# A change to a kernel

A Trainium2 kernel in raw Bass. Each change is traced through the code before it is run; then its result is given, and at the end why.

## The inputs

From the reference program:

~~~python
D_MODEL = 1024
BATCH = 1
SEQ = 256
DEPTH = 2
CHUNK = 64
Q_BLOCK = 128
N_MIXERS = 3
N_HEADS = 16
HEAD_DIM = D_MODEL // N_HEADS
INNER = N_HEADS * HEAD_DIM
IDX_HEADS = 8
IDX_DIM = 64
TOPK_MAX = 256
DIFF_HEADS = N_HEADS // 2
DIFF_DIM = HEAD_DIM
ROPE_THETA = 10000.0
LN_EPS = 1e-5
RMS_EPS = 1e-5
ALPHA = (2.0 * DEPTH) ** 0.25
BETA = (8.0 * DEPTH) ** -0.25
A_IN = 4 * INNER + IDX_HEADS * IDX_DIM + IDX_HEADS + IDX_DIM
B_IN = 4 * INNER
C_IN = 4 * INNER
N_MEM = 256
GRID_W = 64
EPS = 1e-6
FOURIER_GROUPS = 4
FOURIER_GROUP_DIM = D_MODEL // 8
FOURIER_WIDTH = FOURIER_GROUPS * FOURIER_GROUP_DIM
NA_HEADS = 4
NA_HEAD_DIM = D_MODEL // 8
NA_WIDTH = NA_HEADS * NA_HEAD_DIM
NA_KH = 8
NA_KW = 16
AB_IN_WIDTH = FOURIER_WIDTH + 3 * NA_WIDTH
AB_OUT_WIDTH = FOURIER_WIDTH + NA_WIDTH
CONV_WIDTH = 3
XA_HEADS = 4
XA_HEAD_DIM = D_MODEL // XA_HEADS
D_FF = 2 * D_MODEL
N_EVEN = (DEPTH + 1) // 2
N_ODD = DEPTH // 2
_drawn_inputs = setup_inputs
def setup_inputs(seed=0):
    out = dict(first_inputs(seed))
    for name, value in second_inputs(seed + 1).items():
        if name != "x":
            out[name + "_2"] = value
    return out
def setup_inputs(seed=0):
    import zlib
    import numpy as np
    out = dict(_drawn_inputs(seed))
    spreads = {}
    factors = {'rpb_2': 8.0, 'xa_norm_g_2': 3.354, 'ffn_conv_b_2': 3.534}
    for name, (base, spread) in spreads.items():
        noise = np.random.default_rng([zlib.crc32(name.encode()), seed]).standard_normal(out[name].shape)
        drawn = base * np.exp(spread * noise) if base else spread * noise
        out[name] = __import__('jax').numpy.asarray(drawn.astype(out[name].dtype))
    for name, factor in factors.items():
        out[name] = (out[name] * factor).astype(out[name].dtype)
    return out
~~~

## The kernel

This version passes the check below. Parts that the changes do not touch are left out, as marked.

~~~python
import math
from contextlib import ExitStack
import numpy as np
import concourse.bass as bass
from concourse import mybir
F32 = mybir.dt.float32
F32R = mybir.dt.float32r
ALU = mybir.AluOpType
ACT = mybir.ActivationFunctionType
P = 128
D = 1024
S = 256
KT = D // P
CW = 256
# ... lines 15 to 29 left out
for _name, _n in (("ln_g0", 8), ("ln_g1", 8), ("ln_b0", 8), ("ln_b1", 8), ("mem", 8), ("mix0", 8), ("mix1", 8),
                  ("xa0", 8), ("xa1", 8), ("ffn0", 8), ("ffn1", 8), ("fin", 8), ("conv_c", 24),
# ... lines 32 to 37 left out
for _name, _n in (("ident", 128), ("cos", 256), ("sin", 256), ("adm", 512), ("before", 384), ("beforeneg", 384),
# ... lines 39 to 44 left out
def schedule():
    phases, at, count = {}, 0, {"act": 0, "dve": 0}
    order = []
    def add(name, chunks, reader, outs=None, deep=1):
        nonlocal at
        p = Phase()
        p.name, p.n0, p.n, p.deep, p.reader = name, at, chunks, deep, reader
        p.outs = outs if outs is not None else chunks // deep
        p.base = count[reader]
        p.end = p.base + p.outs
        count[reader] += p.outs
        p.pair = 2 * (len(order) % 2)
        p.before = order[-2] if len(order) >= 2 else None
        at += chunks
        phases[name] = p
        order.append(p)
# ... lines 61 to 81 left out
    for l in "01":
        if l == "1":
            add("cb", 4, "dve")
            add("cc", 4, "dve")
            add("cu", 4, "dve")
# ... lines 87 to 93 left out
        add("fg" + l, 8, "dve")
        add("fd" + l, 8, "dve", deep=2)
    return phases, at
PH, NCHUNK = schedule()
# ... lines 98 to 103 left out
XBASE = bases(*[(u, 4) for u in ("first", "B", "mix0", "xa0", "ffn0", "mix1", "xa1", "ffn1")])
GBASE = bases(("A", 8), ("B", 8), ("ffn0", 8), ("conv", 4), ("ffn1", 8))
YBASE = bases(("A", 8), ("B", 8), ("F", 4), ("N", 4), ("X0", 4), ("ffn0", 8), ("conv", 4), ("X1", 4), ("ffn1", 8))
UBASE = bases(("A", 16), ("N", 4), ("X0", 4), ("X1", 4))
OBASE = bases(("A", 16), ("B", 16), ("F", 4), ("N", 4), ("X0", 4), ("X1", 4))
CBASE = bases(("ffn0", 8), ("conv", 4), ("ffn1", 8))
GEBASE = bases(("ffn0", 8), ("ffn1", 8))
# ... lines 111 to 115 left out
def build(nc, w, xt, memt, vecs, cst, wki, wwi, dft, rpb, out):
    ctx = ExitStack()
    with ctx:
# ... lines 119 to 140 left out
        rb = sb("rb", [P, S])
# ... lines 142 to 151 left out
        def wk(i):
            return work[:, 512 * i:512 * i + 512]
        def wk3(i):
            return wk(i).rearrange("p (a b) -> p a b", a=2)
# ... lines 156 to 158 left out
        def vc(name, j):
            return vec[:, VEC[name] + j:VEC[name] + j + 1]
        def b3(i):
            return bank[i][:, :].rearrange("p (a b) -> p a b", a=2)
# ... lines 163 to 173 left out
        score, selneg = wk3(8), wk3(9)
# ... lines 175 to 180 left out
        w_used = sem("w_used")
        act_evac, dve_evac = sem("act_evac"), sem("dve_evac")
        evac = {"act": act_evac, "dve": dve_evac}
        filled = sem("filled")
        ki_full, wi_full, wi_ready = sem("ki_full"), sem("wi_full"), sem("wi_ready")
        rope_rot, rope_cos, rope_done = sem("rope_rot"), sem("rope_cos"), sem("rope_done")
        is_full, rel_ready, is_added = sem("is_full"), sem("rel_ready"), sem("is_added")
        picked = sem("picked")
        x_hi, x_lo = sem("x_hi"), sem("x_lo")
        sq_ready, acc_done = sem("sq_ready"), sem("acc_done")
        st_full, st_read, st_pow, st_diag = sem("st_full"), sem("st_read"), sem("st_pow"), sem("st_diag")
        bc_full, rb_ready = sem("bc_full"), sem("rb_ready")
        s_full, s_read, e_done, p_ready = sem("s_full"), sem("s_read"), sem("e_done"), sem("p_ready")
        t_full, t_evac, o_full = sem("t_full"), sem("t_evac"), sem("o_full")
        y_hi, g_lo = sem("y_hi"), sem("g_lo")
        z_full, z_abs, z_ln, z_sp = sem("z_full"), sem("z_abs"), sem("z_ln"), sem("z_sp")
        z_masked, z_neg, c_full, z_arg, z_prob = sem("z_masked"), sem("z_neg"), sem("c_full"), sem("z_arg"), sem("z_prob")
        f_full, f_copied = sem("f_full"), sem("f_copied")
        ln_c, ln_g, ln_h = sem("ln_c"), sem("ln_g"), sem("ln_h")
        gate_in, cv_ready, ge_ready, pf_ready = sem("gate_in"), sem("cv_ready"), sem("ge_ready"), sem("pf_ready")
        m_norm, m_hi, m_lo = sem("m_norm"), sem("m_hi"), sem("m_lo")
        bias_ready, zero_ready, padded = sem("bias_ready"), sem("zero_ready"), sem("padded")
        chain_act, chain_dve, chain_pool = sem("chain_act"), sem("chain_dve"), sem("chain_pool")
        fin_ready = sem("fin_ready")
# ... lines 205 to 214 stand in the diff
            def load(n, slot):
                sp.dma_start(raw[:, slot, :, :], w[n]).then_inc(raw_full[slot], 16)
            for n in range(RAW_SLOTS):
                load(n, n)
            rest = NCHUNK - RAW_SLOTS
            with sp.Fori(1, 1 + rest // RAW_SLOTS) as i:
                for c in range(RAW_SLOTS):
                    sp.wait_ge(lo_ready, 2 * RAW_SLOTS * i - 2 * RAW_SLOTS + 2 * c + 2)
                    sp.dma_start(raw[:, c, :, :],
                                 w[bass.ds(RAW_SLOTS * i + c, 1)].rearrange("o p k n -> (o p) k n")
                                 ).then_inc(raw_full[c], 16)
            for n in range(NCHUNK - rest % RAW_SLOTS, NCHUNK):
                sp.wait_ge(lo_ready, 2 * (n - RAW_SLOTS) + 2)
                load(n, n % RAW_SLOTS)
            for c in range(4):
                sp.wait_ge(fin_ready, 2 * c + 2)
                sp.dma_start(out[:, 2 * c:2 * c + 2, :], gt[:, 2 * c:2 * c + 2, :]).then_inc(stored, 16)
            sp.wait_ge(stored, 64)
            sp.wait_ge(m_saved, 32)
        @block.tensor
        def _(pe):
            def enter(p):
                if p.before is not None:
                    pe.wait_ge(evac[p.before.reader], p.before.end)
            def project(name, oh, ol, ready, tok=False, hooks={}, tile0=0):
                p = PH[name]
                enter(p)
                per = 2 * p.deep
                def round_(i, first):
                    for c in range(per):
                        n = per * i + (p.n0 + c)
                        slot = (p.n0 + c) % 2
                        b = b3(p.pair + c // p.deep)
                        k0 = (c % p.deep) * KT
                        if c % p.deep == 0 and not first:
                            pe.wait_ge(evac[p.reader], 2 * i + (p.base + c // p.deep - 1))
                        for j in range(2):
# ... lines 252 to 265 left out
                            if not tok:
                                mm.then_inc(w_used, 1)
                            elif j == 1:
                                mm.then_inc(w_used, 2)
                            if first and (c, j) in hooks:
                                hooks[(c, j)]()
                rounds = p.n // per
                if hooks or p.base < 2:
# ... lines 274 to 302 left out
            def soft_attention(name, heads, score_ops, value_ops, group, p):
                u0 = UBASE[name]
                enter(p)
                def scores(a):
# ... lines 307 to 309 left out
                    for t in range(2):
                        ops = score_ops(a, t)
                        for j, (l, r) in enumerate(ops):
                            mm = pe.matmul(b3(4 + a % 2)[:, t, :], l, r, start=(j == 0), stop=(j == len(ops) - 1))
                    mm.then_inc(s_full, 1)
                def turn(a):
# ... lines 316 to 319 left out
                    pr = wk3((2, 3, 6)[a % 3])
                    for s in range(2):
                        for t in range(2):
                            mm = pe.transpose(b3(6 + a % 2)[:, s, t * P:t * P + P], pr[:, t, s * P:s * P + P], ident)
                    mm.then_inc(t_full, 1)
                def values(a):
# ... lines 326 to 328 left out
                    if a % group == 0 and g >= 2:
                        pe.wait_ge(dve_evac, p.base + g - 1)
                    for o, sl in value_ops(a, p.pair + g % 2):
                        for s in range(2):
                            mm = pe.matmul(o, v[:, s, sl], wk3(4 + a % 2)[:, s, :], start=(s == 0), stop=(s == 1))
# ... lines 334 to 354 left out
            project("qi", xh, xl, x_ready("first"))
# ... lines 356 to 358 left out
            for a in range(IH):
                if a >= 2:
                    pe.wait_ge(rel_ready, a - 1)
                for t in range(2):
                    mm = pe.matmul(b3(4 + a % 2)[:, t, :], qiz[:, a, t * P:t * P + P], ki, start=True, stop=True)
# ... lines 364 to 369 left out
            pe.wait_ge(act_evac, PH["va"].end)
            soft_attention("A", NH, lambda a, t: [(qz[:, a, t * P:t * P + P], kt[:, a // 2, :])],
                           lambda a, b: [(bank[b][HD * (a % 2):HD * (a % 2) + HD, 0:S], slice(HD * a, HD * a + HD))],
                           2, PH["attA"])
# ... lines 374 to 383 left out
            pe.wait_ge(act_evac, PH["vb"].end)
            pb = PH["attB"]
# ... lines 386 to 394 left out
            def z_sums(a):
# ... lines 396 to 398 left out
                b, sp_ = bank[6 + a % 2], wk(4 + a % 2)
# ... lines 400 to 403 left out
            def z_values(a):
                pe.wait_ge(z_prob, a + 1)
                g = a // 2
                if a % 2 == 0 and g >= 2:
                    pe.wait_ge(dve_evac, pb.base + g - 1)
                r = slice(HD * (a % 2), HD * (a % 2) + HD)
                b, pr, cols = bank[pb.pair + g % 2], wk(8 + a % 2), slice(HD * a, HD * a + HD)
# ... lines 411 to 428 left out
            pe.wait_ge(act_evac, PH["zf"].end)
            pe.wait_ge(dft_in, 32)
            pf = PH["fourier"]
# ... lines 432 to 439 left out
            def f_channels(g):
                pe.wait_ge(f_copied, g + 1)
                if g >= 2:
                    pe.wait_ge(dve_evac, pf.base + g - 1)
                b = bank[pf.pair + g % 2]
                pe.matmul(b[:, 0:S], dft_c[:, 0:P], wk(g % 2)[:, 0:S], start=True, stop=False)
                pe.matmul(b[:, 0:S], dft_c[:, P:S], wk(g % 2)[:, S:2 * S], start=False, stop=True).then_inc(o_full, 1)
# ... lines 447 to 451 left out
            pe.wait_ge(dve_evac, PH["kn"].end)
            pe.wait_ge(act_evac, PH["vn"].end)
            pn = PH["attN"]
            soft_attention("N", 4, lambda a, t: [(qz[:, a, t * P:t * P + P], kt[:, a, :])],
                           lambda a, b: [(bank[b][:, 0:S], slice(P * a, P * a + P))], 1, pn)
            project("oab", yh, yl, lambda k: (dve_evac, (pf.base + k if k < 4 else pn.base + k - 4) + 1))
            for l in "01":
                if l == "1":
                    project("cb", xh, xl, x_ready("mix1"), hooks=norm_hooks("mix1"))
                    project("cc", xh, xl, nothing)
                    project("cu", xh, xl, nothing)
                    project("oc", yh, yl, lambda k: (g_lo, GBASE["conv"] + k // 2 + 1) if k % 2 == 0 else None)
# ... lines 464 to 471 left out
                pe.wait_ge(act_evac, PH["vx" + l].end)
                pe.wait_ge(dve_evac, PH["qx" + l].end)
                pa = PH["attX" + l]
                soft_attention("X" + l, 4,
                               lambda a, t: [(qz[:, 2 * a + j, t * P:t * P + P], kt[:, 2 * a + j, :]) for j in range(2)],
                               lambda a, b: [(b3(b)[:, j, :], slice(CW * a + P * j, CW * a + P * j + P)) for j in range(2)],
                               1, pa)
                project("ox" + l, yh, yl,
                        lambda k, pa=pa: (dve_evac, pa.base + k // 2 + 1) if k % 2 == 0 else None)
                project("fu" + l, xh, xl, x_ready("ffn" + l), hooks=norm_hooks("ffn" + l))
                project("fg" + l, xh, xl, nothing)
                project("fd" + l, yh, yl,
                        lambda k, l=l: (g_lo, GBASE["ffn" + l] + k // 2 + 1) if k % 2 == 0 else None)
# ... lines 485 to 487 left out
        def _(act):
            chain = Chain(act, chain_act)
            def hi(h_):
                if h_ >= 2 * NCHUNK:
                    return
                n, j = divmod(h_, 2)
                if j == 0:
                    act.wait_ge(raw_full[n % RAW_SLOTS], 16 * (n // RAW_SLOTS + 1))
                if h_ >= 4:
                    act.wait_ge(w_used, h_ - 3)
                part = slice(j * P, j * P + P)
                act.activation(wh[:, n % 2, :, part], raw[:, n % RAW_SLOTS, :, part], ACT.Copy).then_inc(hi_ready, 1)
            def chunks(name, evacuate=None):
                p = PH[name]
                for c in range(p.n):
                    n = p.n0 + c
                    hi(2 * n + 3)
                    hi(2 * n + 4)
                    if c % p.deep == p.deep - 1 and evacuate is not None:
                        if p.reader == "act":
                            act.wait_ge(w_used, 2 * n + 2)
                        evacuate(c // p.deep, b3(p.pair + c // p.deep % 2))
            def rope_raw(r, src, width):
                if r >= 2:
                    act.wait_ge(rope_done, r - 1)
                act.activation(wk(r % 2)[:, 0:width], src, ACT.Copy).then_inc(act_evac, 1)
            def flat(b):
                return b.rearrange("p a b -> p (a b)")
            def square(stat, c, src):
# ... lines 517 to 519 left out
                act.activation(wk3(10 + c % 2), src, ACT.Square).then_inc(sq_ready, 1)
            def x_high(c, gain):
                for j in range(2):
                    m = 2 * c + j
                    if gain is None:
                        ins = act.activation(xh[:, m, :], h[:, m, :], ACT.Copy)
                    else:
                        ins = act.activation(xh[:, m, :], h[:, m, :], ACT.Copy, scale=vc(gain, m))
                ins.then_inc(x_hi, 1)
            def residual(name, stat, gain):
                p = PH[name]
                for c in range(p.n):
                    n = p.n0 + c
                    hi(2 * n + 3)
                    hi(2 * n + 4)
                    if c % p.deep == p.deep - 1:
                        o = c // p.deep
                        act.wait_ge(dve_evac, p.base + o + 1)
                        if gain is not None:
                            x_high(o, gain)
                        square(stat, o, h[:, 2 * o:2 * o + 2, :])
            def spread(name):
                act.wait_ge(bc_full, STAT[name] + 1)
                act.activation(rb[:, :], bank[5][:, 0:S], ACT.Copy).then_inc(rb_ready, 1)
            def y_high(key, i, dst, src, s_, value):
                act.wait_ge(s_, value)
                act.activation(dst, src, ACT.Copy).then_inc(y_hi, 1)
            def soft_attention(name, heads, p, high, lag):
                u0, ob = UBASE[name], OBASE[name]
                for t in range(heads + lag):
                    if t < heads:
# ... lines 551 to 553 left out
                        for q in range(2):
                            act.wait_ge(s_read, 2 * u + q + 1)
                            act.activation(wk3((2, 3, 6)[t % 3])[:, q, :], wk3(t % 2)[:, q, :], ACT.Exp,
                                           bias=nmax[:, u, q:q + 1], scale=-1.0,
                                           accum_out=esum[:, u, q:q + 1]).then_inc(e_done, 1)
                    if 2 <= t < heads + 2:
# ... lines 560 to 564 left out
                        act.activation(wk(4 + a % 2), bank[6 + a % 2][:, :], ACT.Copy).then_inc(t_evac, 1)
                    high(t)
            def gated_high(key, p, t, lag):
                if t >= lag and (t - lag) % 2 == 0 and (t - lag) // 2 < 8:
                    g = (t - lag) // 2
                    act.wait_ge(dve_evac, p.base + g + 1)
                    act.activation(yh[:, g, :], wk(10 + g % 2)[:, 0:S], ACT.Copy).then_inc(y_hi, 1)
# ... lines 572 to 579 left out
            for h_ in range(3):
                hi(h_)
# ... lines 582 to 585 left out
            for a in range(IH):
# ... lines 587 to 589 left out
                act.activation(wk(6 + a % 2), bank[4 + a % 2][:, :], ACT.Relu, scale=HD ** -0.5).then_inc(rel_ready, 1)
# ... lines 591 to 599 left out
            soft_attention("A", NH, PH["attA"], lambda t: gated_high("A", PH["attA"], t, 5), 5)
            chunks("oa")
            def layer_norm(l, gain, stat):
# ... lines 603 to 607 left out
                for m in range(KT):
                    act.wait_ge(ln_g, 8 * i + m + 1)
                    act.activation(h[:, m, :], h[:, m, :], ACT.Identity, bias=vc("ln_b" + l, m)).then_inc(ln_h, 1)
                    if m % 2:
                        act.wait_ge(ln_h, 8 * i + m + 1)
                        x_high(m // 2, gain)
                        if stat is not None:
# ... lines 615 to 618 left out
            def q_scaled(c, b):
                act.activation(qz[0:HD, 4 * c:4 * c + 4:2, :], b[0:HD], ACT.Copy, scale=HD ** -0.5)
                act.activation(qz[HD:P, 4 * c + 1:4 * c + 4:2, :], b[HD:P], ACT.Copy, scale=HD ** -0.5).then_inc(act_evac, 1)
            chunks("qb", q_scaled)
            act.wait_ge(mem_in, 16)
            memv = work[:, 0:KT * S].rearrange("p (k s) -> p k s", k=KT)
            def kb(c, b):
                k_copy(c, b)
                square("mem", c, memv[:, 2 * c:2 * c + 2, :])
            chunks("kb", kb)
            spread("mem")
            def vb(c, b):
                v_copy(c, b)
                act.wait_ge(m_norm, 2 * c + 2)
                act.activation(yh[:, KT + 2 * c:KT + 2 * c + 2, :], memv[:, 2 * c:2 * c + 2, :], ACT.Copy).then_inc(m_hi, 1)
            chunks("vb", vb)
            chunks("gb", gate)
            act.wait_ge(m_lo, 4)
            act.dma_start(m_scratch[0], yh[:, KT:, :].bitcast(F32).rearrange("p k s -> p (k s)")).then_inc(m_saved, 16)
# ... lines 638 to 643 stand in the diff
                    act.wait_ge(z_full, t + 1)
                    if t >= 2:
                        act.wait_ge(z_sp, t - 1)
                    act.activation(z, bank[4 + t % 2][:, 0:ZW], ACT.Abs).then_inc(z_abs, 1)
                    act.wait_ge(z_abs, t + 1)
                    chain(act.activation(z, z, ACT.Exp, scale=-1.0))
                    act.activation(z, z, ACT.Ln, bias=1.0).then_inc(z_ln, 1)
                if 3 <= t < NH + 3:
                    a = t - 3
                    pr = wk(8 + a % 2)[:, 0:ZW]
                    act.wait_ge(z_arg, a + 1)
                    act.activation(pr, pr, ACT.Exp).then_inc(z_prob, 1)
                gated_high("B", pb, t, 6)
            act.wait_ge(o_full, OBASE["B"] + NH)
            act.dma_start(nabias.rearrange("p h t s -> p (h t s)"), rpb).then_inc(rpb_in, 16)
            act.dma_start(gflat[:, 0:1024], dft[:, 0:1024]).then_inc(dft_in, 16)
            act.dma_start(gflat[:, 1024:1280], dft[:, 1024:1280]).then_inc(dft_in, 16)
            chunks("ob")
            layer_norm("1", "mix0", "mix0")
            def scaled_tokens(dst):
                def f(c, b):
                    act.wait_ge(st_pow, POW["mix0"] + 1)
                    for t in range(2):
                        ins = act.activation(dst[:, t, CW * c:CW * c + CW], b[:, t, :], ACT.Copy, scale=rt[:, t:t + 1])
                    ins.then_inc(act_evac, 1)
# ... lines 669 to 674 left out
            pf = PH["fourier"]
            for g in range(5):
                if g < 4:
                    act.wait_ge(f_full, g + 1)
                    if g >= 2:
                        act.wait_ge(o_full, OBASE["F"] + g - 1)
                    act.activation(wk(g % 2), bank[6 + g % 2][:, :], ACT.Copy).then_inc(f_copied, 1)
                if g >= 1:
                    a = g - 1
                    y_high("F", a, yh[:, a, :], bank[pf.pair + a % 2][:, 0:S], o_full, OBASE["F"] + a + 1)
            def plain_high(name, heads, tiles, first):
                p = PH["att" + name]
                def f(t):
                    if t >= 4:
                        a = t - 4
                        act.wait_ge(o_full, OBASE[name] + a + 1)
                        act.activation(yh[:, first + tiles * a:first + tiles * a + tiles, :],
                                       b3(p.pair + a % 2)[:, 0:tiles, :], ACT.Copy).then_inc(y_hi, 1)
                return f
            soft_attention("N", 4, PH["attN"], plain_high("N", 4, 1, 4), 4)
            residual("oab", "xa0", "xa0")
            def products(key, n, name, gelu):
                def high(c):
# ... lines 698 to 714 stand in the diff
                    act.wait_ge(w_used, 2 * (fd.n0 + fd.n))
                    act.wait_ge(m_saved, 32)
                    act.dma_start(yh[:, KT:, :].bitcast(F32).rearrange("p k s -> p (k s)"), m_scratch[0]).then_inc(m_back, 16)
                    act.dma_start(yl[:, KT:, :].bitcast(F32).rearrange("p k s -> p (k s)"), m_scratch[1]).then_inc(m_back, 16)
                    spread("mix1")
                    chunks("cb")
                    chunks("cc")
                    products("conv", 4, "cu", False)
                    residual("oc", "xa1", "xa1")
                chunks("kx" + l, k_copy)
                chunks("vx" + l, v_copy)
                spread("xa" + l)
                chunks("qx" + l)
                soft_attention("X" + l, 4, PH["attX" + l], plain_high("X" + l, 4, 2, 0), 4)
                residual("ox" + l, "ffn" + l, "ffn" + l)
                spread("ffn" + l)
                chunks("fu" + l)
                products("ffn" + l, 8, "fg" + l, True)
                if l == "0":
# ... lines 734 to 737 left out
        def _(dve):
            chain = Chain(dve, chain_dve)
            def both(*instructions):
                for ins in instructions:
                    chain.n += 1
                    ins.then_inc(chain_dve, 1)
                dve.wait_ge(chain_dve, chain.n)
            def lo(h_):
                if h_ >= 2 * NCHUNK:
                    return
                n, j = divmod(h_, 2)
                dve.wait_ge(hi_ready, h_ + 1)
                part = slice(j * P, j * P + P)
                dve.tensor_tensor(wl[:, n % 2, :, part], raw[:, n % RAW_SLOTS, :, part],
                                  wh[:, n % 2, :, part].bitcast(F32), ALU.subtract).then_inc(lo_ready, 1)
            def chunks(name, evacuate=None, between=None):
                p = PH[name]
                for c in range(p.n):
                    n = p.n0 + c
                    lo(2 * n + 3)
                    lo(2 * n + 4)
                    if c % p.deep == p.deep - 1 and evacuate is not None:
                        dve.wait_ge(w_used, 2 * n + 2)
                        evacuate(c // p.deep, b3(p.pair + c // p.deep % 2))
                    if between is not None:
                        between(c)
            def rotate(r, width):
# ... lines 765 to 768 left out
                for q in range(4):
                    to, frm = slice(32 * q, 32 * q + 32), slice(32 * (q ^ 1), 32 * (q ^ 1) + 32)
                    sines = sinT[frm, :].unsqueeze(1).broadcast_to([32, n, S])
                    ins = dve.tensor_tensor(wk(4 + r % 2)[to, 0:width].rearrange("p (a b) -> p a b", a=n),
                                            wk(r % 2)[frm, 0:width].rearrange("p (a b) -> p a b", a=n),
                                            sines, ALU.mult)
                ins.then_inc(rope_rot, 1)
            def x_low(c, use, gain):
                dve.wait_ge(x_hi, XBASE[use] + c + 1)
                if gain is None:
# ... lines 779 to 781 left out
                for j in range(2):
                    m = 2 * c + j
                    ins = dve.scalar_tensor_tensor(xl[:, m, :], h[:, m, :], vc(gain, m), xh[:, m, :].bitcast(F32),
                                                   ALU.mult, ALU.subtract)
                ins.then_inc(x_lo, 1)
            def diagonal(name, src):
                for t in range(2):
                    dve.tensor_scalar(diag[:, t, :], ident, src[:, t:t + 1], None, ALU.mult).then_inc(st_diag, 1)
            def inverse_rms(name, eps):
                dve.wait_ge(st_full, STAT[name] + 1)
                dve.tensor_scalar(stat[:, :], bank[4][:, 0:2], 1.0 / D, eps, ALU.mult, ALU.add).then_inc(st_read, 1)
                dve.wait_ge(st_pow, POW[name] + 1)
                diagonal(name, rt)
            def residual(name, use, gain, alpha=None):
                p = PH[name]
                for c in range(p.n):
                    n = p.n0 + c
                    lo(2 * n + 3)
                    lo(2 * n + 4)
                    if c % p.deep == p.deep - 1:
                        o = c // p.deep
                        dve.wait_ge(w_used, 2 * n + 2)
                        hc, b = h[:, 2 * o:2 * o + 2, :], b3(p.pair + o % 2)
                        if alpha is None:
                            dve.tensor_tensor(hc, b, hc, ALU.add).then_inc(dve_evac, 1)
                        else:
                            hf = hc.rearrange("p a b -> p (a b)")
                            dve.scalar_tensor_tensor(hf, hf, alpha, bank[p.pair + o % 2][:, :], ALU.mult,
                                                     ALU.add).then_inc(dve_evac, 1)
                        if use is not None and o >= 1:
                            x_low(o - 1, use, gain)
                if use is not None:
                    x_low(3, use, gain)
            def soft_attention(name, heads, bias, scale, extra, lag):
                u0 = UBASE[name]
                for t in range(heads + lag):
                    if t < heads:
# ... lines 819 to 822 left out
                        for q in range(2):
                            dve.tensor_tensor_reduce(wk3(t % 2)[:, q, :], b3(4 + t % 2)[:, q, :], bias(t)[:, q, :],
                                                     -scale, 3.0e38, ALU.add, ALU.min,
                                                     nmax[:, u, q:q + 1]).then_inc(s_read, 1)
                    if 1 <= t < heads + 1:
                        u = u0 + t - 1
                        dve.wait_ge(e_done, 2 * u + 2)
                        chain(dve.reciprocal(erec[:, u, :], esum[:, u, :]))
                        pr = wk3((2, 3, 6)[(t - 1) % 3])
                        for q in range(2):
                            dve.tensor_scalar(pr[:, q, :], pr[:, q, :], erec[:, u, q:q + 1], None,
                                              ALU.mult).then_inc(p_ready, 1)
                    extra(t)
            def gated(key, p, lag):
                def f(t):
                    if t >= lag and (t - lag) % 2 == 0 and (t - lag) // 2 < 8:
                        g = (t - lag) // 2
                        dve.wait_ge(o_full, OBASE[key] + 2 * g + 2)
                        if g >= 2:
                            dve.wait_ge(g_lo, GBASE[key] + g - 1)
                        dve.tensor_tensor(wk(10 + g % 2)[:, 0:S], bank[p.pair + g % 2][:, 0:S], gt[:, g, :],
                                          ALU.mult).then_inc(dve_evac, 1)
                return f
            def plain_low(name, tiles, first):
                p = PH["att" + name]
                def f(t):
                    if t >= 4:
                        a = t - 4
                        m = slice(first + tiles * a, first + tiles * a + tiles)
                        dve.wait_ge(y_hi, YBASE[name] + a + 1)
                        dve.tensor_tensor(yl[:, m, :], b3(p.pair + a % 2)[:, 0:tiles, :], yh[:, m, :].bitcast(F32),
                                          ALU.subtract).then_inc(dve_evac, 1)
                return f
            for c in range(4):
                x_low(c, "first", None)
            for h_ in range(3):
                lo(h_)
# ... lines 860 to 862 left out
            dve.tensor_scalar(wi[:, :, :].rearrange("p a b -> p (a b)"), bank[4][:, 0:2 * IH], IH ** -0.5, None,
                              ALU.mult).then_inc(wi_ready, 1)
# ... lines 865 to 867 left out
            for a in range(IH):
                dve.wait_ge(rel_ready, a + 1)
                for t in range(2):
                    if a >= 1:
                        dve.wait_ge(is_added, 2 * a - 1 + t)
                    dve.scalar_tensor_tensor(score[:, t, :], wk3(6 + a % 2)[:, t, :], wi[:, t, a:a + 1],
                                             (score if a else adm)[:, t, :], ALU.mult, ALU.add).then_inc(is_added, 1)
            dve.wait_ge(is_added, 2 * IH)
            chunks("ka", lambda c, b: rotate(7 + c, 2 * S))
            def pick(c):
                both(*[dve.max(top8[:, t, :], score[:, t, :]) for t in range(2)])
                both(*[dve.match_replace(score[:, t, :], top8[:, t, :], score[:, t, :], TAKEN) for t in range(2)])
# ... lines 880 to 882 left out
            chain(dve.tensor_scalar(selneg, score, 0.5 * TAKEN, NEG, ALU.is_gt, ALU.mult))
            soft_attention("A", NH, lambda a: selneg, HD ** -0.5, gated("A", PH["attA"], 5), 5)
            def layer_norm(l, use, gain):
                i = int(l)
                dve.wait_ge(st_full, STAT["mean" + l] + 1)
                chain(dve.tensor_scalar(stat[:, :], bank[4][:, 0:2], 1.0 / D, None, ALU.mult))
                diagonal("mean" + l, stat)
                dve.wait_ge(bc_full, STAT["mean" + l] + 1)
                for c in range(4):
                    hc = h[:, 2 * c:2 * c + 2, :]
                    dve.tensor_tensor(hc, hc, bank[5][:, 0:S].unsqueeze(1).broadcast_to([P, 2, S]),
# ... lines 894 to 897 left out
                for m in range(KT):
                    dve.scalar_tensor_tensor(h[:, m, :], h[:, m, :], vc("ln_g" + l, m), bank[5][:, 0:S], ALU.mult,
                                             ALU.mult).then_inc(ln_g, 1)
# ... lines 901 to 908 left out
            def mem(c):
                if c == 0:
                    dve.wait_ge(rb_ready, 1)
                for m in (2 * c, 2 * c + 1):
                    dve.scalar_tensor_tensor(memv[:, m, :], memv[:, m, :], vc("mem", m), rb[:, :], ALU.mult,
                                             ALU.mult).then_inc(m_norm, 1)
# ... lines 915 to 924 left out
            zgate = gated("B", PH["attB"], 5)
            for t in range(NH + 5):
                if 2 <= t < NH + 2:
# ... lines 928 to 932 left out
                    dve.tensor_tensor(wk(8 + a % 2)[:, 0:ZW], wk(6 + a % 2)[:, 0:ZW], bank[6 + a % 2][:, 0:ZW],
                                      ALU.subtract).then_inc(z_arg, 1)
                if t < NH:
# ... lines 936 to 939 left out
                    dve.scalar_tensor_tensor(wk(2 + t % 2)[:, 0:ZW], b, 0.0, wk(t % 2)[:, 0:ZW], ALU.max,
# ... lines 941 to 943 left out
                    dve.tensor_tensor(wk(6 + t % 2)[:, 0:ZW], b, c_("beforeneg"), ALU.add).then_inc(z_neg, 1)
# ... lines 945 to 947 left out
            def bias(c):
                dve.wait_ge(rpb_in, 16)
                for t in range(2):
                    dve.scalar_tensor_tensor(nabias[:, c, t, :], nabias[:, c, t, :], 1.0 / NA_SCALE, c_("colneg"),
                                             ALU.mult, ALU.add).then_inc(bias_ready, 1)
            def times_rb(dst):
                def f(c, b):
                    dve.tensor_tensor(dst[:, 2 * c:2 * c + 2, :], b, rb[:, :].unsqueeze(1).broadcast_to([P, 2, S]),
                                      ALU.mult).then_inc(dve_evac, 1)
                return f
            inverse_rms("mix0", RMS_EPS)
            chunks("zf", between=bias)
            dve.wait_ge(rb_ready, RBS["mix0"] + 1)
            chunks("qn", times_rb(qz), between=lambda c: bias(2 + c))
            chunks("kn", times_rb(kt))
            chunks("vn")
            pf = PH["fourier"]
            for g in range(4):
                dve.wait_ge(y_hi, YBASE["F"] + g + 1)
                dve.tensor_tensor(yl[:, g, :], bank[pf.pair + g % 2][:, 0:S], yh[:, g, :].bitcast(F32),
                                  ALU.subtract).then_inc(dve_evac, 1)
# ... lines 969 to 1015 stand in the diff
                inverse_rms("xa" + l, RMS_EPS)
                dve.wait_ge(rb_ready, RBS["xa" + l] + 1)
                chunks("qx" + l, times_rb(qz))
                dve.wait_ge(zero_ready, 1)
                soft_attention("X" + l, 4, lambda a: adm, XA_SCALE, plain_low("X" + l, 2, 0), 4)
                residual("ox" + l, "ffn" + l, "ffn" + l)
                inverse_rms("ffn" + l, RMS_EPS)
# ... lines 1023 to 1034 stand in the diff
                    residual("fd1", None, None)
            inverse_rms("fin", RMS_EPS)
            dve.wait_ge(bc_full, STAT["fin"] + 1)
            for m in range(KT):
                dve.scalar_tensor_tensor(gt[:, m, :], h[:, m, :], vc("fin", m), bank[5][:, 0:S], ALU.mult,
                                         ALU.mult).then_inc(fin_ready, 1)
        @block.gpsimd
        def _(pool):
            chain = Chain(pool, chain_pool)
            pool.memset(ones[:, :], 1.0).then_inc(filled, 1)
            pool.memset(half[:, :], -0.5).then_inc(filled, 1)
            pool.memset(qiz[:, :, :], 0.0).then_inc(filled, 1)
            pool.memset(qz[0:HD, 1:NH:2, :], 0.0).then_inc(filled, 1)
            pool.wait_ge(filled, 4)
            pool.memset(qz[HD:P, 0:NH:2, :], 0.0).then_inc(filled, 1)
            pool.wait_ge(filled, 5)
            def rope(r, width, targets):
                n = width // S
                t1 = wk(2 + r % 2)[:, 0:width].rearrange("p (a b) -> p a b", a=n)
                t2 = wk(4 + r % 2)[:, 0:width].rearrange("p (a b) -> p a b", a=n)
                pool.wait_ge(act_evac, r + 1)
                pool.tensor_tensor(t1, wk(r % 2)[:, 0:width].rearrange("p (a b) -> p a b", a=n),
                                   cosT.unsqueeze(1).broadcast_to([P, n, S]), ALU.mult).then_inc(rope_cos, 1)
                pool.wait_ge(rope_cos, r + 1)
                pool.wait_ge(rope_rot, r + 1)
                for dst, rows in targets:
                    if rows.start > 0:
                        chain(ins)
                    ins = pool.tensor_tensor(dst, t1[rows], t2[rows], ALU.add)
                ins.then_inc(rope_done, 1)
# ... lines 1065 to 1067 left out
            def sum_up(name, source):
                first = source(0)
                for c in range(1, 4):
                    if c >= 2:
                        pool.wait_ge(acc_done, 3 * STAT[name] + c - 1)
                    a = first if c == 1 else acc[:, :, :]
                    pool.tensor_tensor(acc[:, :, :], a, source(c), ALU.add).then_inc(acc_done, 1)
            def squares(name):
                def source(c):
                    pool.wait_ge(sq_ready, SQ[name] + c + 1)
                    return wk3(10 + c % 2)
                return source
            def stream(name):
                def source(c):
                    pool.wait_ge(dve_evac, PH[name].base + c + 1)
# ... lines 1083 to 1090 left out
            def gated_low(key, g):
                pool.wait_ge(y_hi, YBASE[key] + g + 1)
                pool.tensor_tensor(yl[:, g, :], wk(10 + g % 2)[:, 0:S], yh[:, g, :].bitcast(F32),
                                   ALU.subtract).then_inc(g_lo, 1)
            def product(key, c, a, b):
                if c >= 2:
                    pool.wait_ge(g_lo, GBASE[key] + c - 1)
                pool.tensor_tensor(wk3(7 + c % 2), a, b, ALU.mult).then_inc(pf_ready, 1)
            def product_low(key, c):
                pool.wait_ge(y_hi, YBASE[key] + c + 1)
                pool.tensor_tensor(yl[:, 2 * c:2 * c + 2, :], wk3(7 + c % 2), yh[:, 2 * c:2 * c + 2, :].bitcast(F32),
                                   ALU.subtract).then_inc(g_lo, 1)
            def ffn_products(key):
                for c in range(8):
                    pool.wait_ge(ge_ready, GEBASE[key] + c + 1)
                    product(key, c, wk3(5 + c % 2), qz[:, 2 * c:2 * c + 2, :])
                    if c >= 1:
                        product_low(key, c - 1)
                product_low(key, 7)
# ... lines 1110 to 1116 left out
            rope(0, S, [(ki.unsqueeze(1), slice(0, P))])
# ... lines 1118 to 1129 left out
            for t in range(NH + 6):
                if t < NH:
# ... lines 1132 to 1135 left out
                    pool.tensor_tensor(wk(4 + t % 2)[:, 0:ZW], wk(2 + t % 2)[:, 0:ZW], c_("before"),
                                       ALU.mult).then_inc(z_masked, 1)
# ... lines 1138 to 1147 left out
            for c in range(5):
                if c < 4:
                    pool.wait_ge(dve_evac, PH["cu"].base + c + 1)
                    if c >= 2:
                        pool.wait_ge(cv_ready, CBASE["conv"] + c - 1)
                    pool.tensor_tensor(cpad[c % 2][:, :, 1:S + 1], wk3(5 + c % 2), kt[:, 2 * c:2 * c + 2, :],
                                       ALU.mult).then_inc(gate_in, 1)
                if c >= 1:
                    a = c - 1
                    pool.wait_ge(cv_ready, CBASE["conv"] + a + 1)
                    product("conv", a, wk3(3 + a % 2), qz[:, 2 * a:2 * a + 2, :])
                if c >= 2:
                    product_low("conv", c - 2)
            product_low("conv", 3)
# ... lines 1162 to 1166 left out
def tables():
# ... lines 1168 to 1179 left out
    before = np.concatenate([p[:, None] < s[None, :], p[:, None] < p[None, :]], 1)
    put("before", before.astype(np.float32))
    put("beforeneg", np.where(before, 0.0, NEG))
# ... lines 1183 to 1201 left out
def kernel(**inputs):
# ... lines 1203 to 1207 left out
    def cols(a, lo, hi):
        return [tiled(a[r:r + D, c:c + CW]) for c in range(lo, hi, CW) for r in range(0, a.shape[0], D)]
    wa, wb = x["w_in_a"][0], x["w_in_b"][0]
    IQ = 4 * D
    chunks = cols(wa, IQ, IQ + 512) + cols(wa, 0, 4 * D) + cols(x["w_out_a"][0], 0, D)
# ... lines 1213 to 1227 left out
    for l in range(2):
# ... lines 1229 to 1232 left out
        put(f"ffn{l}", x["ffn_norm_g_2"][l])
        put(f"fconv{l}", x["ffn_conv_w_2"][l])
        put(f"fbias{l}", x["ffn_conv_b_2"][l])
    put("mem", x["mem_norm_g_2"])
    put("fin", x["final_norm_g_2"])
    put("conv_c", x["conv_c_2"][0])
# ... lines 1239 to 1244 left out
    args = [nc.dram_tensor(k, a.shape, F32, kind="ExternalInput").ap() for k, a in arrays.items()]
    args.append(nc.dram_tensor("y", (P, KT, S), F32, kind="ExternalOutput").ap())
# ... lines 1247 to 1250 left out
~~~

## The check

Each version is built for the chip and then run in the instruction-level simulator with its race detector on. The run must end, and the outputs must be finite and agree with the reference within bounds. A version can fail by a data race, a semaphore race, a deadlock, NaN or inf, wrong values, a read of memory that it has not written, or a refusal by the build. The simulator fills memory that was never written with NaN and refuses most reads of bytes that still belong to an earlier tile. The race detector takes semaphore waits and drains, with what follows from them, as order. Queue order serves between TensorE's matmuls and transposes, except in the row-tile case below; on another engine it does not order a compute instruction's write after an earlier compute instruction's read, whatever the distance. It also counts as data races, when nothing orders them, two engines on one PSUM bank and 32-partition quadrant, reads included; two matmuls from different row tiles of one tiling mode into one bank and quadrant; and two Pool instructions in which different Q7 cores both read or both write the same 16 partitions, the cores being counted from each operand's start partition. A wait on an engine's compute instruction covers its earlier compute instructions. Most reads of SBUF or PSUM bytes last written under another tensor's name are refused, padding included.

## Change 1, to the kernel above

~~~diff
--- before.py
+++ after.py
@@ -205,10 +205,14 @@
         class Chain:
             def __init__(self, eng, s):
                 self.eng, self.s, self.n = eng, s, 0
-            def __call__(self, ins):
+            def signal(self, ins):
                 self.n += 1
                 ins.then_inc(self.s, 1)
+            def wait(self):
                 self.eng.wait_ge(self.s, self.n)
+            def __call__(self, ins):
+                self.signal(ins)
+                self.wait()
         block = ctx.enter_context(nc.Block())
         @block.sync
         def _(sp):
@@ -638,6 +642,7 @@
             act.dma_start(m_scratch[1], yl[:, KT:, :].bitcast(F32).rearrange("p k s -> p (k s)")).then_inc(m_saved, 16)
             ZW = S + P
             pb = PH["attB"]
+            act.preload_act_table_set("natural_log_exp_and_others")
             for t in range(NH + 5):
                 if t < NH:
                     z = wk(t % 2)[:, 0:ZW]
@@ -698,17 +703,18 @@
                     act.wait_ge(pf_ready, CBASE[key] + c + 1)
                     act.activation(yh[:, 2 * c:2 * c + 2, :], wk3(7 + c % 2), ACT.Copy).then_inc(y_hi, 1)
                 p = PH[name]
-                for c in range(p.n):
-                    hi(2 * (p.n0 + c) + 3)
-                    hi(2 * (p.n0 + c) + 4)
-                    if gelu:
-                        act.wait_ge(cv_ready, CBASE[key] + c + 1)
-                        if c >= 2:
-                            act.wait_ge(pf_ready, CBASE[key] + c - 1)
-                        act.activation(wk(5 + c % 2), wk(3 + c % 2), ACT.Gelu).then_inc(ge_ready, 1)
-                    if c >= 1:
-                        high(c - 1)
-                high(p.n - 1)
+                for c in range(p.n + 2):
+                    if c < p.n:
+                        hi(2 * (p.n0 + c) + 3)
+                        hi(2 * (p.n0 + c) + 4)
+                    if gelu and 1 <= c <= p.n:
+                        a = c - 1
+                        act.wait_ge(cv_ready, CBASE[key] + a + 1)
+                        if a >= 2:
+                            act.wait_ge(pf_ready, CBASE[key] + a - 1)
+                        act.activation(wk(5 + a % 2), wk(3 + a % 2), ACT.Gelu).then_inc(ge_ready, 1)
+                    if c >= 2:
+                        high(c - 2)
             for l in "01":
                 if l == "1":
                     fd = PH["fd0"]
@@ -969,47 +975,60 @@
             dve.wait_ge(bias_ready, 8)
             soft_attention("N", 4, lambda a: nabias[:, a, :, :], NA_SCALE, plain_low("N", 1, 4), 4)
             residual("oab", "xa0", "xa0")
-            def convolve(key, c, w0, bias_, buf):
-                i = CBASE[key] + c
+            def convolution(key, c, taps, bias_, tiles):
                 cv, cp = wk3(3 + c % 2), cpad[c % 2]
-                if c >= 2:
-                    if bias_ is not None:
-                        dve.wait_ge(ge_ready, GEBASE[key] + c - 1)
-                    else:
-                        dve.wait_ge(pf_ready, i - 1)
-                first = []
-                for j in range(2):
-                    m = 2 * c + j
-                    first.append(dve.tensor_scalar(cv[:, j, :], cp[:, j, 1:S + 1], vc(w0, buf + m),
-                                                   vc(bias_, m) if bias_ is not None else 0.0, ALU.mult, ALU.add))
-                both(*first)
-                both(*[dve.scalar_tensor_tensor(cv[:, j, :], cp[:, j, 0:S], vc(w0, 2 * c + j), cv[:, j, :], ALU.mult,
-                                                ALU.add) for j in range(2)])
-                for j in range(2):
-                    ins = dve.scalar_tensor_tensor(cv[:, j, :], cp[:, j, 2:S + 2], vc(w0, 2 * buf + 2 * c + j),
-                                                   cv[:, j, :], ALU.mult, ALU.add)
-                ins.then_inc(cv_ready, 1)
+                def centre():
+                    if c >= 2:
+                        if bias_ is not None:
+                            dve.wait_ge(ge_ready, GEBASE[key] + c - 1)
+                        else:
+                            dve.wait_ge(pf_ready, CBASE[key] + c - 1)
+                    for j in range(2):
+                        chain.signal(dve.tensor_scalar(cv[:, j, :], cp[:, j, 1:S + 1], vc(taps, tiles + 2 * c + j),
+                                                       vc(bias_, 2 * c + j) if bias_ is not None else 0.0,
+                                                       ALU.mult, ALU.add))
+                def before():
+                    chain.wait()
+                    for j in range(2):
+                        chain.signal(dve.scalar_tensor_tensor(cv[:, j, :], cp[:, j, 0:S], vc(taps, 2 * c + j),
+                                                              cv[:, j, :], ALU.mult, ALU.add))
+                def after():
+                    chain.wait()
+                    for j in range(2):
+                        ins = dve.scalar_tensor_tensor(cv[:, j, :], cp[:, j, 2:S + 2], vc(taps, 2 * tiles + 2 * c + j),
+                                                       cv[:, j, :], ALU.mult, ALU.add)
+                    ins.then_inc(cv_ready, 1)
+                return centre, before, after
+            def convolved(name, key, evacuate, padded_, taps, bias_, tiles):
+                p = PH[name]
+                for c in range(p.n + 1):
+                    n = p.n0 + c
+                    steps = convolution(key, c - 1, taps, bias_, tiles) if c else None
+                    if c < p.n:
+                        lo(2 * n + 3)
+                    if steps:
+                        padded_(c - 1)
+                        steps[0]()
+                        steps[1]()
+                    if c < p.n:
+                        lo(2 * n + 4)
+                    if steps:
+                        steps[2]()
+                    if c < p.n:
+                        dve.wait_ge(w_used, 2 * n + 2)
+                        evacuate(c, b3(p.pair + c % 2))
             for l in "01":
                 if l == "1":
                     inverse_rms("mix1", RMS_EPS)
                     dve.wait_ge(rb_ready, RBS["mix1"] + 1)
                     chunks("cb", times_rb(qz))
                     chunks("cc", times_rb(kt))
-                    pc = PH["cu"]
-                    for c in range(pc.n):
-                        n = pc.n0 + c
-                        lo(2 * n + 3)
-                        lo(2 * n + 4)
-                        dve.wait_ge(w_used, 2 * n + 2)
+                    def scaled(c, b):
                         if c >= 2:
                             dve.wait_ge(gate_in, c - 1)
-                        dve.tensor_tensor(wk3(5 + c % 2), b3(pc.pair + c % 2), rb[:, :].unsqueeze(1).broadcast_to([P, 2, S]),
+                        dve.tensor_tensor(wk3(5 + c % 2), b, rb[:, :].unsqueeze(1).broadcast_to([P, 2, S]),
                                           ALU.mult).then_inc(dve_evac, 1)
-                        if c >= 1:
-                            dve.wait_ge(gate_in, c)
-                            convolve("conv", c - 1, "conv_c", None, 8)
-                    dve.wait_ge(gate_in, 4)
-                    convolve("conv", 3, "conv_c", None, 8)
+                    convolved("cu", "conv", scaled, lambda c: dve.wait_ge(gate_in, c + 1), "conv_c", None, 8)
                     residual("oc", "xa1", "xa1")
                 chunks("kx" + l)
                 chunks("vx" + l)
@@ -1023,12 +1042,11 @@
                 dve.wait_ge(rb_ready, RBS["ffn" + l] + 1)
                 chunks("fu" + l, times_rb(qz))
                 dve.wait_ge(padded, 4 + 4 * int(l))
-                def gate_chunk(c, b, l=l):
+                def gate_chunk(c, b):
                     dve.tensor_tensor(cpad[c % 2][:, :, 1:S + 1], b, rb[:, :].unsqueeze(1).broadcast_to([P, 2, S]),
                                       ALU.mult).then_inc(dve_evac, 1)
-                    dve.wait_ge(dve_evac, PH["fg" + l].base + c + 1)
-                    convolve("ffn" + l, c, "fconv" + l, "fbias" + l, 16)
-                chunks("fg" + l, gate_chunk)
+                convolved("fg" + l, "ffn" + l, gate_chunk,
+                          lambda c, p=PH["fg" + l]: dve.wait_ge(dve_evac, p.base + c + 1), "fconv" + l, "fbias" + l, 16)
                 if l == "0":
                     residual("fd0", "mix1", "mix1")
                 else:
~~~

### Trace

1. Hunks in order.
   - `Chain` gains `signal` and `wait`, and `__call__` does both.
   - `act.preload_act_table_set("natural_log_exp_and_others")` is added before the z loop.
   - ACT `products` runs `p.n + 2` trips, with Gelu one chunk late and `high` two late. It touches wk 3..8, `yh`, `ge_ready`, `y_hi`.
   - `convolve` is split into `centre`, `before`, `after`, and the new `convolved` driver runs conv(c-1) around the two `lo` calls of trip c. It touches `cpad[0..1]`, wk3(3/4), `chain_dve`, `cv_ready`.
   - `cu` uses `convolved` with `scaled`, and `fg` uses it with `gate_chunk`.

2. `Chain`: `__call__` does `n += 1`, `then_inc`, `wait_ge(s, n)`, as before. `both` updates the same `chain.n` and still serves `pick`. All `chain_dve` increments come from DVE instructions. `centre` raises n by 2 and `before` waits for that n. `before` raises n by 2 more and `after` waits again. Each wait asks for every increment issued so far, so no subset of them can meet it. Nothing clears the semaphore.

3. Table preload: does the chosen set lack a function of the following loop? That loop uses Abs, Exp, Ln, and Copy through `gated_high`. The Trainium skill's page "ScalarE: Activation LUTs" says this set holds both exp and ln, while cheap functions (copy, identity, abs) are in every set. The later Gelu needs a load of its own, which that page says the compiler back end places before each activation needing one. The call touches no tile and no semaphore. Whether the builder offers this method is not shown, which leaves a small residual risk.

4. Indices and closures. `vc(taps, tiles + 2c + j)` with tiles 8 or 16 equals the old `buf + m`, and the last tap is `2 * tiles + 2c + j`, as before. The bias is `2c + j`, the old m. `convolution` receives c as an argument, so its closures hold the right chunk. `padded_` is called with one argument and p is bound by default. At c = 0 `steps` is None. At c = p.n only the convolution runs, giving conv 0..7 for fg and 0..3 for cu. Each `lo(2n+3)` and `lo(2n+4)` is still called once, in ascending order.

5. cpad in `fg`, read after write. Trip 1: `padded_(0)` waits `dve_evac >= base + 1`, which is the evacuation of trip 0, and `centre(0)` reads `cpad[0]` after it. Trip 5 waits base + 5 and reads chunk 4. Trip 8 waits base + 8 for chunk 7. Pad columns are guarded by the kept `padded` wait.

6. cpad in `fg`, write after read. Does the evacuation of chunk 2 in trip 2 overwrite `cpad[0]` while `after(0)` still reads it? DVE queue order does not count here. `after(0)` is issued in trip 1. In trip 2 `centre(1)` signals two increments and `before(1)` calls `chain.wait()` on them. Those instructions come later on DVE than `after(0)`, so the wait covers it. Only then is `gate_chunk(2)` issued. The same holds for trip 7: `before(6)` covers `after(5)`, and `cpad[1]` is free. Chunk 1 evacuated in trip 1 uses the buffer that conv(0) does not read.

7. Buffer wk3(3 + c%2). `centre(2)` in `fg` waits `ge_ready >= GEBASE + 1`, so Gelu 0 has read it, and `centre(7)` waits +6, so Gelu 5 is done. In `cu`, `centre(2)` waits `pf_ready >= CBASE + 1`, so product 0 is done. The in-place `before` follows `centre` by `chain.wait`, and `after` follows `before` likewise. `cv_ready` is raised on the last `after` instruction, whose completion covers the j = 0 one. Gelu and the Pool product wait for it.

8. `lo(2n+4)` now sits between `before` and `after`. It waits `hi_ready` and writes `wl`. Its slot is freed because `hi(h)` waited `w_used >= h-3` before raising `hi_ready`. It shares nothing with cv or cpad.

9. Cycle in `fg`? Take trip 4, n = n0 + 4. `lo(2n+3)` needs ACT trip 4. ACT trip 3 must first pass Gelu 2 (needs conv(2), DVE trip 3, done) and high(1) (needs product 1, which needs Gelu 1 from ACT trip 2). `centre(3)` needs Gelu 1, from ACT trip 2. `lo(2n+4)` needs `w_used >= 2n+1`: PE needs half 2n, produced by `lo` of trip 2, and its bank freed by evacuation 2, from trip 2. Then the evacuation needs `w_used >= 2n+2`, with half 2n+1 from trip 3. Everything points backwards.

10. First and last trips in `fg`. ACT trip 1 runs Gelu 0 after conv(0) of DVE trip 1. That conv depends on `lo(2n+3)`, whose `hi` ACT issues before Gelu. The `lo(2n+4)` ahead of `after(0)` also has its `hi` issued before Gelu 0. ACT trip 8 runs Gelu 7, waiting product 5, then high(6); trip 9 runs high(7). Pool product 7 waits `product_low(5)`, needing high(5) of ACT trip 7, which is before Gelu 7. `y_hi` rises exactly eight times.

11. wk(5 + a%2) and wk3(7 + c%2). Gelu a waits `pf_ready >= CBASE + a - 1`, so product a-2 has read its buffer. Product c waits `g_lo` for `product_low(c-2)`, itself after high(c-2). The later `high` only prolongs use, which this wait respects.

12. `cu`: does Pool close a cycle? Pool chunk c waits evacuation c and, from c = 2, `cv_ready` for conv(c-2). DVE trip 3 waits `gate_in >= 3`, Pool chunk 2, which needs evacuation 2 and conv(0), both earlier. `scaled(3)` waits `gate_in >= 2`. DVE trip 4 waits `gate_in >= 4`, Pool chunk 3, needing evacuation 3 and conv(1). Pool trip 3 also does product 2 (conv(2), DVE trip 3) and `product_low(1)` (high(1), ACT trip 3, after its `hi` calls). Neither `hi` depends on Pool trip 3. Pool trip 4 takes conv(3) for product 3, then low(2), whose high(2) is ACT trip 4. High(3) is trip 5, so four `y_hi` result.

13. Pool's overwrite of `cpad[0]` for chunk 2 waits conv(0) through `cv_ready`. DVE's overwrite of wk3(5) for chunk 2 waits `gate_in >= 1`. Both were needed before and both remain.

14. Phase exits. After the last ACT trip the next phase's `hi` calls begin. DVE trip 8 issues no `lo`, and fd0's first halves were already split during `fg`. PE in `fd0` waits for `g_lo`, produced by steps 10 and 11. Repadding for ffn1 is in omitted lines; conv(7) still precedes every DVE instruction of the next phase.

15. No fault follows from the printed lines. The riskiest new access is the evacuation of chunk c into `cpad[c % 2]` after `after(c-2)`. The `chain.wait()` of `before(c-1)` closes it. The remaining doubt is the builder's handling of the preload and the omitted padding lines. The forecast is a pass.

Verdict before the run: it passes the check (chance of passing: 86 in 100).

### Result

The version passed the check.

## Why change 1 passed

A near version deadlocked:

~~~text
DeadlockException: Deadlock detected!
simulate(): machine quiescent with 57 timeline(s) still parked — deadlock:
  core 0 I-3631: parked on SemWait { wait: SyncWait { sync_type: semaphore, id: 114, ant_name: Some("lo_ready"), wait_mode: sem_ge_reg, wait_value: None, wait_reg: Some("PE_tmp_3628") }, receive_overhead_ns: 29 }
  core 0 I-3648: parke
~~~

From that version to this one:

~~~diff
--- before.py
+++ after.py
@@ -704,15 +704,16 @@
                     act.activation(yh[:, 2 * c:2 * c + 2, :], wk3(7 + c % 2), ACT.Copy).then_inc(y_hi, 1)
                 p = PH[name]
-                for c in range(p.n):
-                    hi(2 * (p.n0 + c) + 3)
-                    hi(2 * (p.n0 + c) + 4)
-                    if gelu:
-                        act.wait_ge(cv_ready, CBASE[key] + c + 1)
-                        if c >= 2:
-                            act.wait_ge(pf_ready, CBASE[key] + c - 1)
-                        act.activation(wk(5 + c % 2), wk(3 + c % 2), ACT.Gelu).then_inc(ge_ready, 1)
-                    if c >= 1:
-                        high(c - 1)
-                high(p.n - 1)
+                for c in range(p.n + 2):
+                    if c < p.n:
+                        hi(2 * (p.n0 + c) + 3)
+                        hi(2 * (p.n0 + c) + 4)
+                    if gelu and 1 <= c <= p.n:
+                        a = c - 1
+                        act.wait_ge(cv_ready, CBASE[key] + a + 1)
+                        if a >= 2:
+                            act.wait_ge(pf_ready, CBASE[key] + a - 1)
+                        act.activation(wk(5 + a % 2), wk(3 + a % 2), ACT.Gelu).then_inc(ge_ready, 1)
+                    if c >= 2:
+                        high(c - 2)
             for l in "01":
                 if l == "1":
~~~

The riskiest place is the order of ACT against DVE in the `fg` phases. `convolved` runs conv(c-1) in DVE trip c, after `lo(2 * n + 3)`, which waits for the matching `hi`. Gelu for chunk a needs `cv_ready`, raised by conv(a) in DVE trip a+1.

This version runs Gelu a in ACT trip a+1 (`a = c - 1`), after both `hi` calls of that trip. Every half that DVE splits before finishing conv(a) has its `hi` already issued.

In the near version ACT trip 0 waited `cv_ready >= CBASE + 1` before trip 1 issued `hi(2 * n0 + 5)`. DVE reaches conv(0) only after `lo(2 * n0 + 5)`, so each waited for the other. The message shows I-3631 parked on `lo_ready` with a `PE_tmp` register, likely PE starved of split weights as a consequence; the ACT/DVE pair is read from the code, not named by the message.

`cu` had no such cycle: without Gelu, its `high(c - 1)` needed conv(c-1) from DVE trip c, whose two `hi` calls came first.

The deciding rule comes from the code: each engine follows its queue, and a wait must not need, directly or through another engine's blocked wait, something queued behind it on its own engine.

The trace in hindsight. Step 10 decided it: conv(0) depends on `lo(2n+3)`, "whose `hi` ACT issues before Gelu". That is exactly the edge the near version lacked; step 9 repeats the check at trip 4, and its numbers recount: halves 2n and 2n+1 come from DVE trips 2 and 3.



The pass settles step 3's doubt that the builder accepts the preload, and, for the simulator, step 14's doubt about repadding, which rested on left-out lines. Whether the preload helps on the chip is not run.

To carry over. When one engine's step is delayed by a trip past a wait on weight preparation, recheck each consumer that also issues that preparation: its wait must come after the preparation calls the delayed step needs.
